# A change to a kernel

A Trainium2 kernel in Tile. Each change is traced through the code before it is run; then its result is given, and at the end why.

## The inputs

From the reference program:

~~~python
D_MODEL = 1024
BATCH = 1
SEQ = 512
DEPTH = 2
DEC_BATCH = 1
DEC_SEQ = 256
PAST_LEN = 128
N_MIXERS = 2
N_ATTN_LAYERS = (DEPTH + 1) // 2
N_CONV_LAYERS = DEPTH // 2
HEAD_DIM = 64
N_HEADS = D_MODEL // HEAD_DIM
N_KV_HEADS = N_HEADS // 4
Q_PER_KV = N_HEADS // N_KV_HEADS
WINDOW = 128
BLOCK = 128
N_BUCKETS = 32
MAX_DISTANCE = 128
CONV_WIDTH = 3
D_FF = 4 * D_MODEL
PLE_DIM = 256
EPS = 1e-6
NEG_INF = -1e30
kernel_name = "hybrid_swa_shortconv_encoder"
_drawn_inputs = setup_inputs
def setup_inputs(seed: int = 0) -> dict:
    key = jax.random.key(seed)
    ks = jax.random.split(key, 20)
    f32 = jnp.float32
    D = D_MODEL
    qkv_w = (N_HEADS + 2 * N_KV_HEADS) * HEAD_DIM
    def nrm(k, shape, scale):
        return jax.random.normal(k, shape, f32) * scale
    return {
        "x_prompt": nrm(ks[0], (BATCH, SEQ, D), 1.0),
        "x_sample": nrm(ks[1], (DEC_BATCH, DEC_SEQ, D), 1.0),
        "p_prompt": nrm(ks[2], (DEPTH, BATCH, SEQ, PLE_DIM), 1.0),
        "p_sample": nrm(ks[3], (DEPTH, DEC_BATCH, DEC_SEQ, PLE_DIM), 1.0),
        "rel_bias": nrm(ks[4], (N_BUCKETS, N_HEADS), 0.3),
        "attn_w_qkv": nrm(ks[5], (N_ATTN_LAYERS, D, qkv_w), D ** -0.5),
        "attn_w_o": nrm(ks[6], (N_ATTN_LAYERS, N_HEADS * HEAD_DIM, D), (N_HEADS * HEAD_DIM) ** -0.5),
        "attn_sink": nrm(ks[7], (N_ATTN_LAYERS, N_HEADS), 0.5),
        "conv_w_in": nrm(ks[8], (N_CONV_LAYERS, D, 3 * D), D ** -0.5),
        "conv_w": nrm(ks[9], (N_CONV_LAYERS, CONV_WIDTH, D), CONV_WIDTH ** -0.5),
        "conv_w_out": nrm(ks[10], (N_CONV_LAYERS, D, D), D ** -0.5),
        "mlp_w_up": nrm(ks[11], (DEPTH, D, D_FF), D ** -0.5),
        "mlp_w_down": nrm(ks[12], (DEPTH, D_FF, D), D_FF ** -0.5),
        "ple_w_gate": nrm(ks[13], (DEPTH, D, D), D ** -0.5),
        "ple_w_proj": nrm(ks[14], (DEPTH, PLE_DIM, D), PLE_DIM ** -0.5),
        "norm_mix": 1.0 + nrm(ks[15], (DEPTH, D), 0.05),
        "norm_mlp": 1.0 + nrm(ks[16], (DEPTH, D), 0.05),
        "norm_ple": 1.0 + nrm(ks[17], (DEPTH, D), 0.05),
        "final_norm": 1.0 + nrm(ks[18], (D,), 0.05),
    }
def setup_inputs(seed=0):
    import zlib
    import numpy as np
    out = dict(_drawn_inputs(seed))
    spreads = {}
    factors = {'attn_sink': 54.835, 'norm_ple': 6.243}
    for name, (base, spread) in spreads.items():
        noise = np.random.default_rng([zlib.crc32(name.encode()), seed]).standard_normal(out[name].shape)
        drawn = base * np.exp(spread * noise) if base else spread * noise
        out[name] = __import__('jax').numpy.asarray(drawn.astype(out[name].dtype))
    for name, factor in factors.items():
        out[name] = (out[name] * factor).astype(out[name].dtype)
    return out
~~~

## The kernel

This version passes the check below.

~~~python
from contextlib import ExitStack
import numpy as np
import concourse.bass as bass
import concourse.tile as tile
from concourse import mybir
from concourse._compat import with_exitstack
from concourse.masks import make_identity
F32 = mybir.dt.float32
F32R = mybir.dt.float32r
AF = mybir.ActivationFunctionType
ALU = mybir.AluOpType
AX = mybir.AxisListType
PSUM = bass.MemoryType.PSUM
DRAM = bass.MemoryType.DRAM
P = 128
D = 1024
KB = D // P
SEQS = (512, 256)
T = sum(SEQS)
HEADS, KV, HD = 16, 4, 64
REP = HEADS // KV
FF = 4096
PLE = 256
EPS = 1e-6
NEG = -1e30
CH = 1024
FG = 4
NG = FF // (FG * P)
SKEW = 511
@with_exitstack
def trunk_kernel(ctx: ExitStack, tc: tile.TileContext, a: dict, out: bass.AP):
    nc = tc.nc
    act, dve, pe = nc.scalar, nc.vector, nc.tensor
    const = ctx.enter_context(tc.tile_pool(name="const", bufs=1))
    main = ctx.enter_context(tc.tile_pool(name="main", bufs=1))
    slots = ctx.enter_context(tc.tile_pool(name="slots", bufs=2))
    wp = ctx.enter_context(tc.tile_pool(name="wp", bufs=2))
    stat = ctx.enter_context(tc.tile_pool(name="stat", bufs=1))
    tmp = ctx.enter_context(tc.tile_pool(name="tmp", bufs=3))
    dram = ctx.enter_context(tc.tile_pool(name="dram", bufs=1, space=DRAM))
    vec = const.tile([P, 7 * KB + 3 * KB], F32, name="vec")
    nc.scalar.dma_start(vec[:], a["vec"][:])
    def gain(i, m):
        return vec[:, i * KB + m : i * KB + m + 1]
    def tap(t, m):
        return vec[:, (7 + t) * KB + m : (7 + t) * KB + m + 1]
    sink = const.tile([P, HEADS], F32, name="sink")
    nc.scalar.dma_start(sink[:], a["sink"][:].broadcast_to([P, HEADS]))
    nsink = const.tile([P, HEADS], F32, name="nsink")
    dve.tensor_scalar(nsink[:], sink[:], -1.0, None, ALU.mult)
    ident = const.tile([P, P], F32, name="ident")
    make_identity(nc, ident[:])
    ones32 = const.tile([P, P], F32, name="ones32")
    dve.memset(ones32[:], 1.0)
    ones = const.tile([P, P], F32R, name="ones")
    dve.tensor_copy(ones[:], ones32[:])
    eps = const.tile([P, 1], F32, name="eps")
    dve.memset(eps[:], EPS)
    def split(hi, lo, src):
        act.activation(hi, src, AF.Copy)
        dve.tensor_tensor(lo, src, hi.bitcast(F32), ALU.subtract)
    def weight(src, shape, tag="", bufs=2):
        raw = wp.tile([P, CH], F32, name="wraw", bufs=3)
        nc.sync.dma_start(raw[:], src)
        hi = wp.tile([P, CH], F32R, tag="whi" + tag, name="whi", bufs=bufs)
        lo = wp.tile([P, CH], F32R, tag="wlo" + tag, name="wlo", bufs=bufs)
        split(hi[:], lo[:], raw[:])
        n0, n1 = shape
        return (
            hi[:].rearrange("p (k m) -> p k m", k=n0),
            lo[:].rearrange("p (k m) -> p k m", k=n0),
        )
    def group(ps, terms, start=True, stop=True):
        n = len(terms)
        for i, (wh, wl, xh, xl) in enumerate(terms):
            for j, (w, x) in enumerate(((wh, xh), (wh, xl), (wl, xh))):
                o = 0
                for s in SEQS:
                    pe.matmul(
                        ps[:, o : o + s],
                        lhsT=w,
                        rhs=x[:, o : o + s],
                        start=start and i == 0 and j == 0,
                        stop=stop and i == n - 1 and j == 2,
                    )
                    o += s
    def terms_of(w, xs, col=0):
        hi, lo = w
        return [
            (hi[:, k, col : col + P], lo[:, k, col : col + P], xs[:, 0, k, :], xs[:, 1, k, :])
            for k in range(hi.shape[1])
        ]
    class Norm:
        def __init__(self, i, name):
            self.i, self.name = i, name
            self.xs = slots.tile([P, 2, KB, T], F32R, tag="S", name=f"xs_{name}")
            self.acc = stat.tile([P, T], F32, tag="acc", name=f"acc_{name}")
        def block(self, m, xb):
            g = gain(self.i, m)
            hi, lo = self.xs[:, 0, m, :], self.xs[:, 1, m, :]
            act.activation(hi, xb, AF.Copy, scale=g)
            dve.scalar_tensor_tensor(lo, xb, g, hi.bitcast(F32), ALU.mult, ALU.subtract)
            self.square(m, xb)
        def square(self, m, xb):
            if m == 0:
                act.activation(self.acc[:], xb, AF.Square)
            else:
                sq = tmp.tile([P, T], F32, tag="t", name="sq")
                act.activation(sq[:], xb, AF.Square)
                dve.tensor_tensor(self.acc[:], self.acc[:], sq[:], ALU.add)
        def rstd(self, psum, tag="mm", bufs=None):
            ah = tmp.tile([P, T], F32R, tag="t", name="ah")
            al = tmp.tile([P, T], F32R, tag="t", name="al")
            split(ah[:], al[:], self.acc[:])
            ss = psum.tile([P, 1024], F32, tag=tag, name="ss", bufs=bufs)
            o = 0
            for s in SEQS:
                pe.matmul(ss[:, o : o + s], lhsT=ones[:], rhs=ah[:, o : o + s], start=True, stop=False)
                pe.matmul(ss[:, o : o + s], lhsT=ones[:], rhs=al[:, o : o + s], start=False, stop=True)
                o += s
            act.preload_act_table_set("natural_log_exp_and_others")
            v = tmp.tile([P, T], F32, tag="t", name="v")
            dve.tensor_scalar(v[:], ss[:, :T], 1.0 / D, EPS, ALU.mult, ALU.add)
            ln = tmp.tile([P, T], F32, tag="t", name="ln")
            act.activation(ln[:], ss[:, :T], AF.Ln, scale=1.0 / D, bias=eps[:])
            y = tmp.tile([P, T], F32, tag="t", name="y")
            act.activation(y[:], ln[:], AF.Exp, scale=-0.5)
            act.activation(ln[:], y[:], AF.Square)
            dve.scalar_tensor_tensor(v[:], ln[:], -0.5, v[:], ALU.mult, ALU.mult)
            r = stat.tile([P, T], F32, tag="rstd", name=f"rstd_{self.name}")
            dve.scalar_tensor_tensor(r[:], v[:], 1.5, y[:], ALU.add, ALU.mult)
            return r
    def mixer_attention():
        x = main.tile([P, KB, T], F32, tag="x", name="x_in")
        for m in range(KB):
            nc.sync.dma_start(x[:, m, :], a["x"][m])
        norm = Norm(0, "mix0")
        for m in range(KB):
            norm.block(m, x[:, m, :])
        xs = norm.xs
        with ExitStack() as s1:
            psum = s1.enter_context(tc.tile_pool(name="psA", bufs=2, space=PSUM))
            ap = s1.enter_context(tc.tile_pool(name="attn", bufs=2))
            rb = ap.tile([32, HEADS], F32, name="rb", bufs=1)
            nc.scalar.dma_start(rb[:], a["rel_bias"][:])
            oh = ap.tile([32, 512], F32, tag="L", name="oh", bufs=4)
            nc.scalar.dma_start(oh[:], a["onehot"][:])
            mk = ap.tile([HEADS, 512], F32, tag="L", name="mk", bufs=4)
            nc.scalar.dma_start(mk[:], a["mask"][:].broadcast_to([HEADS, 512]))
            bp = psum.tile([P, 512], F32, tag="O", name="bp", bufs=1)
            pe.matmul(bp[:HEADS, :], lhsT=rb[:], rhs=oh[:], start=True, stop=True)
            brow = ap.tile([HEADS, 512], F32, tag="L", name="brow", bufs=4)
            dve.tensor_tensor(brow[:], bp[:HEADS, :], mk[:], ALU.add)
            skew = dram.tile([HEADS, P * SKEW], F32, name="skew")
            nc.scalar.dma_start(
                skew[:].rearrange("h (i m) -> h i m", i=P),
                brow[:, None, :SKEW].broadcast_to([HEADS, P, SKEW]),
            )
            def project(w, xs):
                ps = psum.tile([P, 1024], F32, tag="mm", name="mm")
                group(ps, terms_of(w, xs))
                return ps
            att = slots.tile([P, 16, T], F32R, tag="S", name="att")
            khh, kll, qst = att[:, 0:4, :], att[:, 4:8, :], att[:, 8:16, :]
            kps = []
            for c in range(2):
                kps.append(project(weight(a["w_k"][c], (KB, P)), xs))
            r = norm.rstd(psum, "S", 1)
            rt = psum.tile([P, 1024], F32, tag="S", name="rt", bufs=1)
            for n in range(T // P):
                pe.transpose(rt[:, n * P : (n + 1) * P], r[:, n * P : (n + 1) * P], ident[:])
            rc = ap.tile([P, T // P], F32, name="rc", bufs=1)
            dve.tensor_copy(rc[:], rt[:, :T].rearrange("p (n t) -> p n t", n=T // P)[:, :, 0])
            for c in range(2):
                t = tmp.tile([P, T], F32, tag="t", name="kt")
                dve.tensor_tensor(t[:], kps[c][:, :T], r[:], ALU.mult)
                for j in range(2):
                    g = 2 * c + j
                    own, other = slice(64 * j, 64 * j + 64), slice(64 - 64 * j, 128 - 64 * j)
                    act.activation(khh[own, g, :], t[own, :], AF.Copy)
                    act.activation(khh[other, g, :], t[own, :], AF.Copy)
                    h = khh[own, g, :].bitcast(F32)
                    dve.tensor_tensor(kll[own, g, :], t[own, :], h, ALU.subtract)
                    dve.tensor_tensor(kll[other, g, :], t[own, :], h, ALU.subtract)
            vv = ap.tile([P, T // P, KV, 2, HD], F32R, name="vv", bufs=1)
            wv = [weight(a["w_v"][i], (4, 256)) for i in range(2)]
            for n in range(T // P):
                ps = psum.tile([P, 1024], F32, tag="mm", name="mm")
                for k in range(KB):
                    xh = xs[:, 0, k, n * P : (n + 1) * P]
                    xl = xs[:, 1, k, n * P : (n + 1) * P]
                    wh, wl = wv[k // 4][0][:, k % 4, :], wv[k // 4][1][:, k % 4, :]
                    pe.matmul(ps[:, :256], lhsT=xh, rhs=wh, start=k == 0, stop=False)
                    pe.matmul(ps[:, :256], lhsT=xh, rhs=wl, start=False, stop=False)
                    pe.matmul(ps[:, :256], lhsT=xl, rhs=wh, start=False, stop=k == KB - 1)
                src = ps[:, :256].rearrange("p (g d) -> p g d", g=KV)
                hi, lo = vv[:, n, :, 0, :], vv[:, n, :, 1, :]
                act.activation(hi, src, AF.Copy, scale=rc[:, n : n + 1])
                dve.scalar_tensor_tensor(lo, src, rc[:, n : n + 1], hi.bitcast(F32), ALU.mult, ALU.subtract)
            def queries(c):
                ps = project(weight(a["w_q"][c], (KB, P)), xs)
                t = tmp.tile([P, T], F32, tag="t", name="qt")
                dve.scalar_tensor_tensor(t[:], ps[:, :T], HD**-0.5, r[:], ALU.mult, ALU.mult)
                for j in range(2):
                    own, other = slice(64 * j, 64 * j + 64), slice(64 - 64 * j, 128 - 64 * j)
                    dst = qst[:, (2 * c + j) % 8, :]
                    act.activation(dst[own, :], t[own, :], AF.Copy)
                    dve.tensor_tensor(dst[other, :], t[own, :], dst[own, :].bitcast(F32), ALU.subtract)
            sfull = main.tile([P, KB, T], F32, tag="x", name="ao")
            def attend(g):
                bias = []
                for hp in range(2):
                    b = ap.tile([P, 2, 384], F32, name="bias", bufs=2)
                    h0 = REP * g + 2 * hp
                    win = skew[h0 : h0 + 2, P - 1 : P - 1 + P * (SKEW - 1)]
                    nc.scalar.dma_start(
                        b[:], win.rearrange("h (i m) -> i h m", i=P)[:, :, :384]
                    )
                    bias.append(b)
                lo_blk = 0
                for s in SEQS:
                    hi_blk = lo_blk + s // P
                    for n in range(lo_blk, hi_blk):
                        k0, k1 = max(n - 1, lo_blk), min(n + 1, hi_blk - 1)
                        nk = k1 - k0 + 1
                        w = nk * P
                        j0 = (k0 - n + 1) * P
                        mx = ap.tile([P, REP], F32, name="mx")
                        lg = []
                        for hp in range(2):
                            S = psum.tile([P, 2, 512], F32, tag="S", name="S", bufs=1)
                            for j in range(2):
                                q = qst[:, (REP * g + 2 * hp + j) % 8, n * P : (n + 1) * P]
                                pe.matmul(S[:, j, :w], lhsT=q, rhs=khh[:, g, k0 * P : k0 * P + w], start=True, stop=False)
                                pe.matmul(S[:, j, :w], lhsT=q, rhs=kll[:, g, k0 * P : k0 * P + w], start=False, stop=True)
                            L = ap.tile([P, 2, 384], F32, tag="L", name="L", bufs=4)
                            dve.tensor_tensor(L[:, :, :w], S[:, :, :w], bias[hp][:, :, j0 : j0 + w], ALU.add)
                            dve.tensor_reduce(mx[:, 2 * hp : 2 * hp + 2], L[:, :, :w], op=ALU.max, axis=AX.X)
                            lg.append(L)
                        hs = slice(REP * g, REP * g + REP)
                        nm = ap.tile([P, REP], F32, name="nm")
                        dve.scalar_tensor_tensor(nm[:], mx[:], -1.0, nsink[:, hs], ALU.mult, ALU.min)
                        es = ap.tile([P, REP], F32, name="es")
                        dve.tensor_tensor(es[:], sink[:, hs], nm[:], ALU.add)
                        act.activation(es[:], es[:], AF.Exp)
                        sm = ap.tile([P, REP], F32, name="sm")
                        for h in range(REP):
                            Lh = lg[h // 2][:, h % 2, :w]
                            act.activation(Lh, Lh, AF.Exp, bias=nm[:, h : h + 1], accum_out=sm[:, h : h + 1])
                        dve.tensor_tensor(sm[:], sm[:], es[:], ALU.add)
                        dve.reciprocal(sm[:], sm[:])
                        for h in range(REP):
                            Lh = lg[h // 2][:, h % 2, :w]
                            dve.tensor_scalar(Lh, Lh, sm[:, h : h + 1], None, ALU.mult)
                        O = psum.tile([P, 512], F32, tag="O", name="O", bufs=1)
                        for b in range(nk):
                            pt = psum.tile([P, 512], F32, tag="PT", name="pt", bufs=1)
                            for h in range(REP):
                                pe.transpose(
                                    pt[:, h * P : (h + 1) * P],
                                    lg[h // 2][:, h % 2, b * P : (b + 1) * P],
                                    ident[:],
                                )
                            ph = ap.tile([P, 512], F32R, name="ph", bufs=2)
                            pl = ap.tile([P, 512], F32R, name="pl", bufs=2)
                            act.activation(ph[:], pt[:], AF.Copy)
                            dve.tensor_tensor(pl[:], pt[:], ph[:].bitcast(F32), ALU.subtract)
                            v = vv[:, k0 + b, g, :, :].rearrange("p a d -> p (a d)")
                            pe.matmul(O[:], lhsT=v, rhs=ph[:], start=b == 0, stop=False)
                            pe.matmul(O[:], lhsT=v, rhs=pl[:], start=False, stop=b == nk - 1)
                        ot = ap.tile([64, 512], F32, name="ot", bufs=1)
                        act.activation(ot[:], O[64:128, :], AF.Copy)
                        for j in range(2):
                            dst = sfull[64 * j : 64 * j + 64, 2 * g : 2 * g + 2, n * P : (n + 1) * P]
                            top = O[0:64, :].rearrange("p (c j q) -> p c j q", c=2, j=2)[:, :, j, :]
                            bot = ot[:].rearrange("p (c j q) -> p c j q", c=2, j=2)[:, :, j, :]
                            dve.tensor_tensor(dst, top, bot, ALU.add)
                    lo_blk = hi_blk
            queries(0)
            queries(1)
            for g in range(KV):
                attend(g)
                if g + 1 < KV:
                    queries(2 * g + 2)
                    queries(2 * g + 3)
            aos = slots.tile([P, 2, KB, T], F32R, tag="S", name="aos")
            for m in range(KB):
                split(aos[:, 0, m, :], aos[:, 1, m, :], sfull[:, m, :])
        return aos
    aos = mixer_attention()
    psum = ctx.enter_context(tc.tile_pool(name="ps", bufs=4, space=PSUM))
    x = main.tile([P, KB, T], F32, tag="x", name="x")
    def fresh(name="mm"):
        return psum.tile([P, 1024], F32, tag="mm", name=name)
    def project_add(w, src, norm):
        for m in range(KB):
            ps = fresh()
            group(ps, terms_of(weight(w[m], (KB, P)), src))
            dve.tensor_tensor(x[:, m, :], x[:, m, :], ps[:, :T], ALU.add)
            norm.block(m, x[:, m, :])
    def mlp(l, norm, nxt):
        xs = norm.xs
        ga = slots.tile([P, 2, 2, FG, T], F32R, tag="S", name=f"act{l}")
        r = None
        for gi in range(NG + 1):
            if gi < NG:
                for f in range(FG):
                    ps = fresh()
                    group(ps, terms_of(weight(a["up"][l, gi * FG + f], (KB, P)), xs))
                    if r is None:
                        r = norm.rstd(psum)
                    t = tmp.tile([P, T], F32, tag="t", name="u")
                    dve.scalar_tensor_tensor(t[:], ps[:, :T], 0.0, r[:], ALU.max, ALU.mult)
                    act.activation(t[:], t[:], AF.Square)
                    split(ga[:, gi % 2, 0, f, :], ga[:, gi % 2, 1, f, :], t[:])
            if gi > 0:
                src = ga[:, (gi - 1) % 2]
                for j in range(KB // 2):
                    w = weight(a["down"][l, (gi - 1) * (KB // 2) + j], (FG, 256))
                    for i in range(2):
                        m = 2 * j + i
                        ps = fresh()
                        group(ps, terms_of(w, src, col=i * P))
                        dve.tensor_tensor(x[:, m, :], x[:, m, :], ps[:, :T], ALU.add)
                        if gi == NG:
                            nxt.block(m, x[:, m, :])
    def ple_inputs(l):
        pr = pp_pool.tile([P, 2, T], F32, tag="p", name="praw", bufs=1)
        nc.sync.dma_start(pr[:], a["p"][l])
        ps = pp_pool.tile([P, 2, 2, T], F32R, tag="ps", name="psplit", bufs=1)
        split(ps[:, 0], ps[:, 1], pr[:])
        return ps
    def ple(l, norm, nxt):
        ps = ple_inputs(l)
        r = None
        for m in range(KB):
            if m % 4 == 0:
                wpj = weight(a["proj"][l, m // 4], (2, 512))
            gp, pp = fresh("gate"), None
            group(gp, terms_of(weight(a["gate"][l, m], (KB, P)), norm.xs))
            if r is None:
                r = norm.rstd(psum)
            pp = fresh("proj")
            group(pp, terms_of(wpj, ps, col=(m % 4) * P))
            t = tmp.tile([P, T], F32, tag="t", name="gt")
            dve.tensor_tensor(t[:], gp[:, :T], r[:], ALU.mult)
            act.activation(t[:], t[:], AF.Sigmoid)
            dve.tensor_tensor(t[:], pp[:, :T], t[:], ALU.mult)
            dve.tensor_tensor(x[:, m, :], x[:, m, :], t[:], ALU.add)
            if hasattr(nxt, "xs"):
                nxt.block(m, x[:, m, :])
            else:
                nxt.square(m, x[:, m, :])
    def mixer_conv(norm, nxt):
        ys = slots.tile([P, 2, KB, T], F32R, tag="S", name="ys")
        r = None
        Z = T + 3
        with tc.tile_pool(name="cv", bufs=2) as cv:
            for m in range(KB):
                cp, up, bp = fresh("c"), None, None
                group(cp, terms_of(weight(a["w_in"][KB + m], (KB, P)), norm.xs))
                if r is None:
                    r = norm.rstd(psum)
                    r2 = cv.tile([P, T], F32, name="rstd2", bufs=1)
                    act.activation(r2[:], r[:], AF.Square)
                up = fresh("u")
                group(up, terms_of(weight(a["w_in"][2 * KB + m], (KB, P)), norm.xs))
                c = tmp.tile([P, T], F32, tag="t", name="c")
                dve.tensor_tensor(c[:], cp[:, :T], r2[:], ALU.mult)
                z = cv.tile([P, Z], F32, name="z")
                y = cv.tile([P, Z], F32, name="y")
                s0, s1 = SEQS
                for o in (0, s0 + 1, T + 2):
                    nc.gpsimd.memset(z[:, o : o + 1], 0.0)
                dve.tensor_tensor(z[:, 1 : 1 + s0], c[:, :s0], up[:, :s0], ALU.mult)
                dve.tensor_tensor(z[:, s0 + 2 : T + 2], c[:, s0:], up[:, s0:T], ALU.mult)
                n = T + 1
                dve.tensor_scalar(y[:, :n], z[:, 0:n], tap(0, m), None, ALU.mult)
                dve.scalar_tensor_tensor(y[:, :n], z[:, 1 : 1 + n], tap(1, m), y[:, :n], ALU.mult, ALU.add)
                dve.scalar_tensor_tensor(y[:, :n], z[:, 2 : 2 + n], tap(2, m), y[:, :n], ALU.mult, ALU.add)
                bp = fresh("b")
                group(bp, terms_of(weight(a["w_in"][m], (KB, P)), norm.xs))
                b = tmp.tile([P, T], F32, tag="t", name="b")
                dve.tensor_tensor(b[:], bp[:, :T], r[:], ALU.mult)
                dve.tensor_tensor(b[:, :s0], b[:, :s0], y[:, :s0], ALU.mult)
                dve.tensor_tensor(b[:, s0:], b[:, s0:], y[:, s0 + 1 : n], ALU.mult)
                split(ys[:, 0, m, :], ys[:, 1, m, :], b[:])
        project_add(a["w_out"], ys, nxt)
    class Last(Norm):
        def __init__(self):
            self.i, self.name = 6, "final"
            self.acc = stat.tile([P, T], F32, tag="acc", name="acc_final")
    pp_pool = ctx.enter_context(tc.tile_pool(name="pp", bufs=1))
    for m in range(KB):
        nc.sync.dma_start(x[:, m, :], a["x"][m])
    n1 = Norm(2, "mlp0")
    project_add(a["w_o"], aos, n1)
    n2 = Norm(4, "ple0")
    mlp(0, n1, n2)
    n3 = Norm(1, "mix1")
    ple(0, n2, n3)
    n4 = Norm(3, "mlp1")
    mixer_conv(n3, n4)
    n5 = Norm(5, "ple1")
    mlp(1, n4, n5)
    n6 = Last()
    ple(1, n5, n6)
    r = n6.rstd(psum)
    for m in range(KB):
        o = tmp.tile([P, T], F32, tag="t", name="o")
        dve.scalar_tensor_tensor(o[:], x[:, m, :], gain(6, m), r[:], ALU.mult, ALU.mult)
        nc.sync.dma_start(out[m], o[:])
def _t5_onehot():
    steps = np.array([1, 2, 3, 4, 5, 6, 7, 8, 12, 16, 23, 32, 46, 64, 91])
    rel = np.arange(512) - 255
    n = np.abs(rel)
    bucket = np.where(rel > 0, 16, 0) + (n[:, None] >= steps[None, :]).sum(1)
    inside = n <= 128
    onehot = np.zeros((32, 512), np.float32)
    onehot[bucket[inside], np.nonzero(inside)[0]] = 1.0
    mask = np.where(inside, 0.0, NEG).astype(np.float32)[None, :]
    return onehot, mask
def _layout(i):
    c = np.ascontiguousarray
    f = {k: np.asarray(v) for k, v in i.items()}
    def cols(w):
        k, m = w.shape
        return c(w.reshape(k // P, P, m // P, P).transpose(2, 1, 0, 3).reshape(m // P, P, k))
    def rows(w, n, step):
        k, m = w.shape
        g = k // (n * P)
        return c(
            w.reshape(g, n, P, m // step, step).transpose(0, 3, 2, 1, 4).reshape(g * (m // step), P, n * step)
        )
    qkv = f["attn_w_qkv"][0]
    x = np.concatenate([f["x_prompt"][0].T, f["x_sample"][0].T], 1)
    p = [
        np.concatenate([f["p_prompt"][l, 0].T, f["p_sample"][l, 0].T], 1).reshape(2, P, T).transpose(1, 0, 2)
        for l in range(2)
    ]
    vecs = [*f["norm_mix"], *f["norm_mlp"], *f["norm_ple"], f["final_norm"], *f["conv_w"][0]]
    onehot, mask = _t5_onehot()
    return {
        "x": c(x.reshape(KB, P, T)),
        "p": c(np.stack(p)),
        "vec": c(np.concatenate([v.reshape(KB, P).T for v in vecs], 1)),
        "sink": c(f["attn_sink"]),
        "rel_bias": c(f["rel_bias"]),
        "onehot": onehot,
        "mask": mask,
        "w_q": cols(qkv[:, : HEADS * HD]),
        "w_k": cols(qkv[:, HEADS * HD : (HEADS + KV) * HD]),
        "w_v": rows(qkv[:, (HEADS + KV) * HD :], 4, 256),
        "w_o": cols(f["attn_w_o"][0]),
        "w_in": cols(f["conv_w_in"][0]),
        "w_out": cols(f["conv_w_out"][0]),
        "up": c(np.stack([cols(w) for w in f["mlp_w_up"]])),
        "down": c(np.stack([rows(w, FG, 256) for w in f["mlp_w_down"]])),
        "gate": c(np.stack([cols(w) for w in f["ple_w_gate"]])),
        "proj": c(np.stack([rows(w, 2, 512) for w in f["ple_w_proj"]])),
    }
def kernel(**inputs):
    import concourse.bacc as _bacc
    from concourse.bass_utils import run_bass_kernel_spmd as _run
    nc = _bacc.Bacc("TRN2", target_bir_lowering=False, num_devices=1)
    arrays, args = {}, {}
    for name, v in _layout(inputs).items():
        arrays[f"in_{name}"] = v
        args[name] = nc.dram_tensor(f"in_{name}", v.shape, mybir.dt.from_np(v.dtype), kind="ExternalInput").ap()
    out = nc.dram_tensor("out", (KB, P, T), F32, kind="ExternalOutput").ap()
    with tile.TileContext(nc) as tc:
        trunk_kernel(tc, args, out)
    r = _run(nc, [arrays], core_ids=[0])
    y = r.results[0]["out"].reshape(D, T)
    s0 = SEQS[0]
    return np.ascontiguousarray(y[:, :s0].T)[None], np.ascontiguousarray(y[:, s0:].T)[None]
~~~

## The check

Each version is built for the chip and then run in the instruction-level simulator with its race detector on. The run must end, and the outputs must be finite and agree with the reference within bounds. A version can fail by a data race, a semaphore race, a deadlock, NaN or inf, wrong values, a read of memory that it has not written, or a refusal by the build. The simulator fills memory that was never written with NaN and refuses most reads of bytes that still belong to an earlier tile. Tile gives a tile its slot at its first write; tiles of one tag take their slots in the order in which the code first writes them, while other ready work may be reordered; a deadlock over slots is found when the kernel is built.

## Change 1, to the kernel above

~~~diff
--- before.py
+++ after.py
@@ -24,9 +24,11 @@
 EPS = 1e-6
 NEG = -1e30
 CH = 1024
+BM, BS, BO, BT, BL = 1, 2, 2, 2, 4
 FG = 4
 NG = FF // (FG * P)
 SKEW = 511
+BACC = dict(dynamic_dma_scratch_size=1024)
 @with_exitstack
 def trunk_kernel(ctx: ExitStack, tc: tile.TileContext, a: dict, out: bass.AP):
     nc = tc.nc
@@ -46,8 +48,6 @@
         return vec[:, (7 + t) * KB + m : (7 + t) * KB + m + 1]
     sink = const.tile([P, HEADS], F32, name="sink")
     nc.scalar.dma_start(sink[:], a["sink"][:].broadcast_to([P, HEADS]))
-    nsink = const.tile([P, HEADS], F32, name="nsink")
-    dve.tensor_scalar(nsink[:], sink[:], -1.0, None, ALU.mult)
     ident = const.tile([P, P], F32, name="ident")
     make_identity(nc, ident[:])
     ones32 = const.tile([P, P], F32, name="ones32")
@@ -70,20 +70,19 @@
             hi[:].rearrange("p (k m) -> p k m", k=n0),
             lo[:].rearrange("p (k m) -> p k m", k=n0),
         )
-    def group(ps, terms, start=True, stop=True):
+    def group(ps, terms, tokens=T):
         n = len(terms)
         for i, (wh, wl, xh, xl) in enumerate(terms):
             for j, (w, x) in enumerate(((wh, xh), (wh, xl), (wl, xh))):
-                o = 0
-                for s in SEQS:
+                for o in range(0, tokens, 512):
+                    e = min(o + 512, tokens)
                     pe.matmul(
-                        ps[:, o : o + s],
+                        ps[:, o:e],
                         lhsT=w,
-                        rhs=x[:, o : o + s],
-                        start=start and i == 0 and j == 0,
-                        stop=stop and i == n - 1 and j == 2,
+                        rhs=x[:, o:e],
+                        start=i == 0 and j == 0,
+                        stop=i == n - 1 and j == 2,
                     )
-                    o += s
     def terms_of(w, xs, col=0):
         hi, lo = w
         return [
@@ -91,6 +90,8 @@
             for k in range(hi.shape[1])
         ]
     class Norm:
+        n = T
+        rtag = "rstd"
         def __init__(self, i, name):
             self.i, self.name = i, name
             self.xs = slots.tile([P, 2, KB, T], F32R, tag="S", name=f"xs_{name}")
@@ -106,57 +107,79 @@
                 act.activation(self.acc[:], xb, AF.Square)
             else:
                 sq = tmp.tile([P, T], F32, tag="t", name="sq")
-                act.activation(sq[:], xb, AF.Square)
-                dve.tensor_tensor(self.acc[:], self.acc[:], sq[:], ALU.add)
+                act.activation(sq[:, : self.n], xb, AF.Square)
+                dve.tensor_tensor(self.acc[:], self.acc[:], sq[:, : self.n], ALU.add)
         def rstd(self, psum, tag="mm", bufs=None):
-            ah = tmp.tile([P, T], F32R, tag="t", name="ah")
-            al = tmp.tile([P, T], F32R, tag="t", name="al")
-            split(ah[:], al[:], self.acc[:])
+            n = self.n
+            def fp(name, dt=F32):
+                return tmp.tile([P, T], dt, tag="t", name=name)[:, :n]
+            ah, al = fp("ah", F32R), fp("al", F32R)
+            split(ah, al, self.acc[:])
             ss = psum.tile([P, 1024], F32, tag=tag, name="ss", bufs=bufs)
-            o = 0
-            for s in SEQS:
-                pe.matmul(ss[:, o : o + s], lhsT=ones[:], rhs=ah[:, o : o + s], start=True, stop=False)
-                pe.matmul(ss[:, o : o + s], lhsT=ones[:], rhs=al[:, o : o + s], start=False, stop=True)
-                o += s
+            for o in range(0, n, 512):
+                e = min(o + 512, n)
+                pe.matmul(ss[:, o:e], lhsT=ones[:], rhs=ah[:, o:e], start=True, stop=False)
+                pe.matmul(ss[:, o:e], lhsT=ones[:], rhs=al[:, o:e], start=False, stop=True)
             act.preload_act_table_set("natural_log_exp_and_others")
-            v = tmp.tile([P, T], F32, tag="t", name="v")
-            dve.tensor_scalar(v[:], ss[:, :T], 1.0 / D, EPS, ALU.mult, ALU.add)
-            ln = tmp.tile([P, T], F32, tag="t", name="ln")
-            act.activation(ln[:], ss[:, :T], AF.Ln, scale=1.0 / D, bias=eps[:])
-            y = tmp.tile([P, T], F32, tag="t", name="y")
-            act.activation(y[:], ln[:], AF.Exp, scale=-0.5)
-            act.activation(ln[:], y[:], AF.Square)
-            dve.scalar_tensor_tensor(v[:], ln[:], -0.5, v[:], ALU.mult, ALU.mult)
-            r = stat.tile([P, T], F32, tag="rstd", name=f"rstd_{self.name}")
-            dve.scalar_tensor_tensor(r[:], v[:], 1.5, y[:], ALU.add, ALU.mult)
+            v, ln, y = fp("v"), fp("ln"), fp("y")
+            dve.tensor_scalar(v, ss[:, :n], 1.0 / D, EPS, ALU.mult, ALU.add)
+            act.activation(ln, ss[:, :n], AF.Ln, scale=1.0 / D, bias=eps[:])
+            act.activation(y, ln, AF.Exp, scale=-0.5)
+            act.activation(ln, y, AF.Square)
+            dve.scalar_tensor_tensor(v, ln, -0.5, v, ALU.mult, ALU.mult)
+            r = stat.tile([P, n], F32, tag=self.rtag, name=f"rstd_{self.name}")
+            dve.scalar_tensor_tensor(r[:], v, 1.5, y, ALU.add, ALU.mult)
             return r
+    pj = [dram.tile([KB, P, T], F32, name=f"pj{l}") for l in range(2)]
+    def load_inputs(l):
+        halves = []
+        for k in range(2):
+            t = tmp.tile([P, T], F32, tag="t", name="p")
+            nc.sync.dma_start(t[:], a["p"][l, :, k, :])
+            halves.append(t)
+        ps = main.tile([P, 2, 2, T], F32R, tag="p", name=f"p{l}")
+        for k in range(2):
+            split(ps[:, 0, k, :], ps[:, 1, k, :], halves[k][:])
+        return ps
+    def project_inputs(l, ps, w, q, psum):
+        for i in range(4):
+            o = psum.tile([P, 1024], F32, tag="mm", name="pj")
+            group(o, terms_of(w, ps, col=i * P))
+            t = tmp.tile([P, T], F32, tag="t", name="pjs")
+            act.activation(t[:], o[:, :T], AF.Copy)
+            nc.sync.dma_start(pj[l][4 * q + i], t[:])
     def mixer_attention():
+        s1, s2 = ExitStack(), ExitStack()
+        psum = s2.enter_context(tc.tile_pool(name="psK", bufs=3, space=PSUM))
+        wpj = weight(a["proj"][0, 0], (2, 512))
+        p0 = load_inputs(0)
         x = main.tile([P, KB, T], F32, tag="x", name="x_in")
+        wk = [weight(a["w_k"][0], (KB, P))]
         for m in range(KB):
             nc.sync.dma_start(x[:, m, :], a["x"][m])
+        project_inputs(0, p0, wpj, 0, psum)
         norm = Norm(0, "mix0")
         for m in range(KB):
             norm.block(m, x[:, m, :])
         xs = norm.xs
-        with ExitStack() as s1:
-            psum = s1.enter_context(tc.tile_pool(name="psA", bufs=2, space=PSUM))
+        with s1:
             ap = s1.enter_context(tc.tile_pool(name="attn", bufs=2))
             rb = ap.tile([32, HEADS], F32, name="rb", bufs=1)
             nc.scalar.dma_start(rb[:], a["rel_bias"][:])
-            oh = ap.tile([32, 512], F32, tag="L", name="oh", bufs=4)
+            oh = ap.tile([32, 512], F32, tag="L", name="oh", bufs=BL)
             nc.scalar.dma_start(oh[:], a["onehot"][:])
-            mk = ap.tile([HEADS, 512], F32, tag="L", name="mk", bufs=4)
+            mk = ap.tile([HEADS, 512], F32, tag="L", name="mk", bufs=BL)
             nc.scalar.dma_start(mk[:], a["mask"][:].broadcast_to([HEADS, 512]))
-            bp = psum.tile([P, 512], F32, tag="O", name="bp", bufs=1)
+            bp = psum.tile([P, 512], F32, tag="S", name="bp", bufs=2)
             pe.matmul(bp[:HEADS, :], lhsT=rb[:], rhs=oh[:], start=True, stop=True)
-            brow = ap.tile([HEADS, 512], F32, tag="L", name="brow", bufs=4)
+            brow = ap.tile([HEADS, 512], F32, tag="L", name="brow", bufs=BL)
             dve.tensor_tensor(brow[:], bp[:HEADS, :], mk[:], ALU.add)
             skew = dram.tile([HEADS, P * SKEW], F32, name="skew")
             nc.scalar.dma_start(
                 skew[:].rearrange("h (i m) -> h i m", i=P),
                 brow[:, None, :SKEW].broadcast_to([HEADS, P, SKEW]),
             )
-            def project(w, xs):
+            def project(w, xs, psum):
                 ps = psum.tile([P, 1024], F32, tag="mm", name="mm")
                 group(ps, terms_of(w, xs))
                 return ps
@@ -164,28 +187,33 @@
             khh, kll, qst = att[:, 0:4, :], att[:, 4:8, :], att[:, 8:16, :]
             kps = []
             for c in range(2):
-                kps.append(project(weight(a["w_k"][c], (KB, P)), xs))
-            r = norm.rstd(psum, "S", 1)
-            rt = psum.tile([P, 1024], F32, tag="S", name="rt", bufs=1)
+                if c:
+                    wk.append(weight(a["w_k"][c], (KB, P)))
+                kps.append(project(wk[c], xs, psum))
+            r = norm.rstd(psum)
+            rc = ap.tile([P, T // P], F32, name="rc", bufs=1)
             for n in range(T // P):
-                pe.transpose(rt[:, n * P : (n + 1) * P], r[:, n * P : (n + 1) * P], ident[:])
-            rc = ap.tile([P, T // P], F32, name="rc", bufs=1)
-            dve.tensor_copy(rc[:], rt[:, :T].rearrange("p (n t) -> p n t", n=T // P)[:, :, 0])
+                rt = psum.tile([P, 512], F32, tag="S", name="rt", bufs=2)
+                pe.transpose(rt[:, :P], r[:, n * P : (n + 1) * P], ident[:])
+                dve.tensor_copy(rc[:, n : n + 1], rt[:, 0:1])
             for c in range(2):
                 t = tmp.tile([P, T], F32, tag="t", name="kt")
                 dve.tensor_tensor(t[:], kps[c][:, :T], r[:], ALU.mult)
+                hi = tmp.tile([P, T], F32R, tag="t", name="kh")
+                lo = tmp.tile([P, T], F32R, tag="t", name="kl")
+                split(hi[:], lo[:], t[:])
                 for j in range(2):
-                    g = 2 * c + j
-                    own, other = slice(64 * j, 64 * j + 64), slice(64 - 64 * j, 128 - 64 * j)
-                    act.activation(khh[own, g, :], t[own, :], AF.Copy)
-                    act.activation(khh[other, g, :], t[own, :], AF.Copy)
-                    h = khh[own, g, :].bitcast(F32)
-                    dve.tensor_tensor(kll[own, g, :], t[own, :], h, ALU.subtract)
-                    dve.tensor_tensor(kll[other, g, :], t[own, :], h, ALU.subtract)
+                    for dst, part in ((khh, hi), (kll, lo)):
+                        for i in range(2):
+                            nc.sync.dma_start(
+                                dst[64 * i : 64 * i + 64, 2 * c + j, :].bitcast(F32),
+                                part[64 * j : 64 * j + 64, :].bitcast(F32),
+                            )
+            project_inputs(0, p0, weight(a["proj"][0, 1], (2, 512)), 1, psum)
             vv = ap.tile([P, T // P, KV, 2, HD], F32R, name="vv", bufs=1)
             wv = [weight(a["w_v"][i], (4, 256)) for i in range(2)]
             for n in range(T // P):
-                ps = psum.tile([P, 1024], F32, tag="mm", name="mm")
+                ps = psum.tile([P, 512], F32, tag="S", name="vp", bufs=2)
                 for k in range(KB):
                     xh = xs[:, 0, k, n * P : (n + 1) * P]
                     xl = xs[:, 1, k, n * P : (n + 1) * P]
@@ -197,15 +225,21 @@
                 hi, lo = vv[:, n, :, 0, :], vv[:, n, :, 1, :]
                 act.activation(hi, src, AF.Copy, scale=rc[:, n : n + 1])
                 dve.scalar_tensor_tensor(lo, src, rc[:, n : n + 1], hi.bitcast(F32), ALU.mult, ALU.subtract)
+            s2.close()
+            psum = s1.enter_context(tc.tile_pool(name="psA", bufs=BM, space=PSUM))
             def queries(c):
-                ps = project(weight(a["w_q"][c], (KB, P)), xs)
+                ps = project(weight(a["w_q"][c], (KB, P)), xs, psum)
                 t = tmp.tile([P, T], F32, tag="t", name="qt")
                 dve.scalar_tensor_tensor(t[:], ps[:, :T], HD**-0.5, r[:], ALU.mult, ALU.mult)
+                hi = tmp.tile([P, T], F32R, tag="t", name="qh")
+                lo = tmp.tile([P, T], F32R, tag="t", name="ql")
+                split(hi[:], lo[:], t[:])
                 for j in range(2):
-                    own, other = slice(64 * j, 64 * j + 64), slice(64 - 64 * j, 128 - 64 * j)
-                    dst = qst[:, (2 * c + j) % 8, :]
-                    act.activation(dst[own, :], t[own, :], AF.Copy)
-                    dve.tensor_tensor(dst[other, :], t[own, :], dst[own, :].bitcast(F32), ALU.subtract)
+                    for i, part in enumerate((hi, lo)):
+                        nc.sync.dma_start(
+                            qst[64 * i : 64 * i + 64, (2 * c + j) % 8, :].bitcast(F32),
+                            part[64 * j : 64 * j + 64, :].bitcast(F32),
+                        )
             sfull = main.tile([P, KB, T], F32, tag="x", name="ao")
             def attend(g):
                 bias = []
@@ -228,20 +262,29 @@
                         mx = ap.tile([P, REP], F32, name="mx")
                         lg = []
                         for hp in range(2):
-                            S = psum.tile([P, 2, 512], F32, tag="S", name="S", bufs=1)
+                            L = ap.tile([P, 2, 384], F32, tag="L", name="L", bufs=BL)
                             for j in range(2):
-                                q = qst[:, (REP * g + 2 * hp + j) % 8, n * P : (n + 1) * P]
-                                pe.matmul(S[:, j, :w], lhsT=q, rhs=khh[:, g, k0 * P : k0 * P + w], start=True, stop=False)
-                                pe.matmul(S[:, j, :w], lhsT=q, rhs=kll[:, g, k0 * P : k0 * P + w], start=False, stop=True)
-                            L = ap.tile([P, 2, 384], F32, tag="L", name="L", bufs=4)
-                            dve.tensor_tensor(L[:, :, :w], S[:, :, :w], bias[hp][:, :, j0 : j0 + w], ALU.add)
-                            dve.tensor_reduce(mx[:, 2 * hp : 2 * hp + 2], L[:, :, :w], op=ALU.max, axis=AX.X)
+                                h = REP * g + 2 * hp + j
+                                S = psum.tile([P, 512], F32, tag="S", name="S", bufs=BS)
+                                q = qst[:, h % 8, n * P : (n + 1) * P]
+                                pe.matmul(S[:, :w], lhsT=q, rhs=khh[:, g, k0 * P : k0 * P + w], start=True, stop=False)
+                                pe.matmul(S[:, :w], lhsT=q, rhs=kll[:, g, k0 * P : k0 * P + w], start=False, stop=True)
+                                dve.tensor_tensor_reduce(
+                                    L[:, j, :w],
+                                    S[:, :w],
+                                    bias[hp][:, j, j0 : j0 + w],
+                                    1.0,
+                                    sink[:, h : h + 1],
+                                    ALU.add,
+                                    ALU.max,
+                                    accum_out=mx[:, 2 * hp + j : 2 * hp + j + 1],
+                                )
                             lg.append(L)
                         hs = slice(REP * g, REP * g + REP)
                         nm = ap.tile([P, REP], F32, name="nm")
-                        dve.scalar_tensor_tensor(nm[:], mx[:], -1.0, nsink[:, hs], ALU.mult, ALU.min)
+                        dve.tensor_scalar(nm[:], mx[:], -1.0, None, ALU.mult)
                         es = ap.tile([P, REP], F32, name="es")
-                        dve.tensor_tensor(es[:], sink[:, hs], nm[:], ALU.add)
+                        dve.tensor_tensor(es[:], sink[:, hs], mx[:], ALU.subtract)
                         act.activation(es[:], es[:], AF.Exp)
                         sm = ap.tile([P, REP], F32, name="sm")
                         for h in range(REP):
@@ -252,9 +295,9 @@
                         for h in range(REP):
                             Lh = lg[h // 2][:, h % 2, :w]
                             dve.tensor_scalar(Lh, Lh, sm[:, h : h + 1], None, ALU.mult)
-                        O = psum.tile([P, 512], F32, tag="O", name="O", bufs=1)
+                        O = psum.tile([P, 512], F32, tag="O", name="O", bufs=BO)
                         for b in range(nk):
-                            pt = psum.tile([P, 512], F32, tag="PT", name="pt", bufs=1)
+                            pt = psum.tile([P, 512], F32, tag="PT", name="pt", bufs=BT)
                             for h in range(REP):
                                 pe.transpose(
                                     pt[:, h * P : (h + 1) * P],
@@ -283,12 +326,16 @@
                 if g + 1 < KV:
                     queries(2 * g + 2)
                     queries(2 * g + 3)
+            p1 = load_inputs(1)
+            for q in range(2):
+                project_inputs(1, p1, weight(a["proj"][1, q], (2, 512)), q, psum)
             aos = slots.tile([P, 2, KB, T], F32R, tag="S", name="aos")
             for m in range(KB):
                 split(aos[:, 0, m, :], aos[:, 1, m, :], sfull[:, m, :])
         return aos
     aos = mixer_attention()
     psum = ctx.enter_context(tc.tile_pool(name="ps", bufs=4, space=PSUM))
+    late = ctx.enter_context(tc.tile_pool(name="late", bufs=1))
     x = main.tile([P, KB, T], F32, tag="x", name="x")
     def fresh(name="mm"):
         return psum.tile([P, 1024], F32, tag="mm", name=name)
@@ -324,33 +371,52 @@
                         dve.tensor_tensor(x[:, m, :], x[:, m, :], ps[:, :T], ALU.add)
                         if gi == NG:
                             nxt.block(m, x[:, m, :])
-    def ple_inputs(l):
-        pr = pp_pool.tile([P, 2, T], F32, tag="p", name="praw", bufs=1)
-        nc.sync.dma_start(pr[:], a["p"][l])
-        ps = pp_pool.tile([P, 2, 2, T], F32R, tag="ps", name="psplit", bufs=1)
-        split(ps[:, 0], ps[:, 1], pr[:])
-        return ps
-    def ple(l, norm, nxt):
-        ps = ple_inputs(l)
+    def gate_block(l, m, w, xs, r, o, n, nxt):
+        gp = fresh("gate")
+        group(gp, terms_of(w, xs[:, :, :, o : o + n]), n)
+        if r is None:
+            r = nxt.prev.rstd(psum)
+        pr = late.tile([P, T], F32, tag="pj", name="pr", bufs=3)
+        nc.sync.dma_start(pr[:, :n], pj[l][m, :, o : o + n])
+        t = tmp.tile([P, T], F32, tag="t", name="gt")
+        dve.tensor_tensor(t[:, :n], gp[:, :n], r[:, o : o + n], ALU.mult)
+        act.activation(t[:, :n], t[:, :n], AF.Sigmoid)
+        dve.tensor_tensor(t[:, :n], pr[:, :n], t[:, :n], ALU.mult)
+        xb = x[:, m, o : o + n]
+        dve.tensor_tensor(xb, xb, t[:, :n], ALU.add)
+        return r
+    def ple(norm, nxt):
         r = None
+        nxt.prev = norm
         for m in range(KB):
-            if m % 4 == 0:
-                wpj = weight(a["proj"][l, m // 4], (2, 512))
-            gp, pp = fresh("gate"), None
-            group(gp, terms_of(weight(a["gate"][l, m], (KB, P)), norm.xs))
-            if r is None:
-                r = norm.rstd(psum)
-            pp = fresh("proj")
-            group(pp, terms_of(wpj, ps, col=(m % 4) * P))
-            t = tmp.tile([P, T], F32, tag="t", name="gt")
-            dve.tensor_tensor(t[:], gp[:, :T], r[:], ALU.mult)
-            act.activation(t[:], t[:], AF.Sigmoid)
-            dve.tensor_tensor(t[:], pp[:, :T], t[:], ALU.mult)
-            dve.tensor_tensor(x[:, m, :], x[:, m, :], t[:], ALU.add)
-            if hasattr(nxt, "xs"):
-                nxt.block(m, x[:, m, :])
+            r = gate_block(0, m, weight(a["gate"][0, m], (KB, P)), norm.xs, r, 0, T, nxt)
+            nxt.block(m, x[:, m, :])
+    def last_ple(norm):
+        r = None
+        held = slots.tile([P, 2, KB - 2, CH], F32R, tag="S", name="gw")
+        ws = []
+        for m in range(KB):
+            if m < 2:
+                w = weight(a["gate"][1, m], (KB, P))
             else:
-                nxt.square(m, x[:, m, :])
+                raw = wp.tile([P, CH], F32, name="wraw", bufs=3)
+                nc.sync.dma_start(raw[:], a["gate"][1, m])
+                split(held[:, 0, m - 2, :], held[:, 1, m - 2, :], raw[:])
+                w = tuple(held[:, i, m - 2, :].rearrange("p (k m) -> p k m", k=KB) for i in range(2))
+            ws.append(w)
+        o = 0
+        for s in SEQS:
+            fin = Last(o, s)
+            fin.prev = norm
+            for m in range(KB):
+                r = gate_block(1, m, ws[m], norm.xs, r, o, s, fin)
+                fin.square(m, x[:, m, o : o + s])
+            rf = fin.rstd(psum)
+            for m in range(KB):
+                y = tmp.tile([P, T], F32, tag="t", name="o")
+                dve.scalar_tensor_tensor(y[:, :s], x[:, m, o : o + s], gain(6, m), rf[:], ALU.mult, ALU.mult)
+                nc.sync.dma_start(out[m, :, o : o + s], y[:, :s])
+            o += s
     def mixer_conv(norm, nxt):
         ys = slots.tile([P, 2, KB, T], F32R, tag="S", name="ys")
         r = None
@@ -387,10 +453,9 @@
                 split(ys[:, 0, m, :], ys[:, 1, m, :], b[:])
         project_add(a["w_out"], ys, nxt)
     class Last(Norm):
-        def __init__(self):
-            self.i, self.name = 6, "final"
-            self.acc = stat.tile([P, T], F32, tag="acc", name="acc_final")
-    pp_pool = ctx.enter_context(tc.tile_pool(name="pp", bufs=1))
+        def __init__(self, o, n):
+            self.i, self.name, self.n, self.rtag = 6, f"final{o}", n, f"rstd{o}"
+            self.acc = stat.tile([P, n], F32, tag="acc", name=f"acc_final{o}")
     for m in range(KB):
         nc.sync.dma_start(x[:, m, :], a["x"][m])
     n1 = Norm(2, "mlp0")
@@ -398,18 +463,12 @@
     n2 = Norm(4, "ple0")
     mlp(0, n1, n2)
     n3 = Norm(1, "mix1")
-    ple(0, n2, n3)
+    ple(n2, n3)
     n4 = Norm(3, "mlp1")
     mixer_conv(n3, n4)
     n5 = Norm(5, "ple1")
     mlp(1, n4, n5)
-    n6 = Last()
-    ple(1, n5, n6)
-    r = n6.rstd(psum)
-    for m in range(KB):
-        o = tmp.tile([P, T], F32, tag="t", name="o")
-        dve.scalar_tensor_tensor(o[:], x[:, m, :], gain(6, m), r[:], ALU.mult, ALU.mult)
-        nc.sync.dma_start(out[m], o[:])
+    last_ple(n5)
 def _t5_onehot():
     steps = np.array([1, 2, 3, 4, 5, 6, 7, 8, 12, 16, 23, 32, 46, 64, 91])
     rel = np.arange(512) - 255
@@ -462,7 +521,7 @@
 def kernel(**inputs):
     import concourse.bacc as _bacc
     from concourse.bass_utils import run_bass_kernel_spmd as _run
-    nc = _bacc.Bacc("TRN2", target_bir_lowering=False, num_devices=1)
+    nc = _bacc.Bacc("TRN2", target_bir_lowering=False, num_devices=1, **BACC)
     arrays, args = {}, {}
     for name, v in _layout(inputs).items():
         arrays[f"in_{name}"] = v
~~~

### Trace

1. The diff, hunk by hunk.
- Constants `BM, BS, BO, BT, BL`, and `BACC` with a 1024-byte DMA scratch.
- `nsink` is removed.
- `group` takes `tokens` and cuts at 512 columns.
- `Norm` gains `n` and `rtag`, and `rstd` works on `n` columns.
- DRAM tiles `pj0` and `pj1`, `load_inputs` (main tag `p`, tmp tag `t`), `project_inputs` (PSUM tag `mm`).
- `mixer_attention`: pool `psK` then `psA`; `bp`, `rt` and `vp` move to tag `S`; K and Q halves are placed by DMA.
- `attend`: one `S` bank per head, with `tensor_tensor_reduce` seeded by `sink`.
- Pool `late`; `gate_block`, `ple`, and `last_ple` with the held weights `gw`; `Last` per sequence.

2. `group`: for tokens 768 the ranges are 0:512 and 512:768, equal to the old SEQS cuts. For 512 there is one range, for 256 the range 0:256. Each stays in one 2 KiB bank, and each bank's first matmul has `start`. Closed.

3. SBUF, in bytes.
- const: 320+64+512+512+512+32 = 1952.
- main: x 24576 + p 12288 = 36864.
- slots: 2×49152 = 98304; `gw` is 2·6·1024·4 = 49152, so no growth.
- wp: 3×4096 + 4×4096 = 28672.
- stat: 3072+3072+2048+1024 = 9216. tmp: 9216. These six sum to 184224.
- attn: 64+12288+32+12288+6144+256+8192+2048 = 41312.

The total is 225536. Active space is 229376; with the scratch at 1024 instead of 16384, about 228,200 remain, so about 2,650 bytes are free. With the former scratch it would not fit, so `BACC` matters, and it is passed to `Bacc`. The later phase holds late 9216 and cv about 15.5 KB in place of 41312. No DMA is issued on gpsimd in the kernel, so the small software ring has no user.

4. PSUM banks. `psK`: mm 3×2 + S 2×1 = 8. `psA`: mm 1×2 + S 2 + O 2 + PT 2 = 8. `ps`: 4×2 = 8. `s2.close()` comes before `psA` opens, and the attention pool opened between them is SBUF. All three fit exactly.

5. Do the `mm` slots of `psK` lock up? The writes go pj×4, K0, K1, ss, pj×4. At `r = norm.rstd(psum)` K0 and K1 hold two slots and `ss` takes the third. `ss` is freed by the `v` and `ln` reads, and K0 and K1 by the `kt` multiplies, which come before the second `project_inputs`. No cycle.

6. Tag `t`, three slots. `rstd` writes ah, al, v, ln, y: ah and al end at the matmuls, leaving v, ln, y. K block: kt, kh, kl; kt ends after `split`, and kh and kl after the four DMAs each. `load_inputs` holds two halves until the split. Every later first write waits only on earlier readers.

7. Tags `whi`/`wlo`, two slots: proj0, wk0, wk1, proj1, wv0, wv1, then queries. wk1 needs proj0 released, whose reader `project_inputs(0, p0, wpj, 0, psum)` is earlier in code; proj1 needs wk0's matmuls, also earlier. In `last_ple` m=0 and m=1 take both slots for the whole phase, and no weight follows, since m≥2 go to `held`. Closed.

8. Tag `S` of slots: xs_ple1 stays live, and `gw` takes the slot of act1, whose last reads are the down matmuls in `mlp(1, ...)`. xs_mlp1 is done before xs_ple1 is first written. No lock.

9. Do `pj0` and `pj1` share one bufs=1 slot? They carry no tag, and their names differ. The code sets `tag=` explicitly wherever differently named tiles should share (`tag="acc"`, `tag=self.rtag`), which agrees with untagged names being separate.

10. K placement: block c holds head 2c in rows 0-63 and 2c+1 in rows 64-127. `dst[64*i...,2*c+j]` from `part[64*j...]` fills both halves with head 2c+j, for hi and lo. Q: i=0 puts hi in rows 0-63, i=1 lo in 64-127. Contracting with duplicated K gives (hi+lo)·K. Formerly j=1 had the halves exchanged, with the same sum. Indices 0..7 wrap with `% 8`; g=0 uses 0-3, g=1 uses 4-7, g=2 again 0-3 after attend(0).

11. Are those DMAs legal? They are on sync, SBUF to SBUF, both sides bitcast to F32, so there is no cast; the Trainium skill ties a casting DMA, a float32r destination included, to GpSimd. The bytes were rounded to F32R by `split` before. Whether a builder check objects to an F32-typed writer of an F32R operand is not shown.

12. `tensor_tensor_reduce`: in0 in PSUM, in1 in SBUF. The Trainium skill allows at most one PSUM tensor input, so this holds. Output `L[:, j, :w]` is SBUF; `sink[:, h:h+1]` is a [P,1] operand; `mx` columns 2hp+j run 0..3, all written. With the initial value `sink`, mx = max(sink, logits). Then nm = -mx, es = exp(sink-mx) ≤ 1, and every exp argument is ≤ 0, so the large sinks cannot overflow. `nsink` has no remaining reader. bias slices j0: 0 or 128, w 256 or 384, end ≤ 384.

13. `rt`: r is alike on all partitions, so column 0 of each transpose holds r of block n; rc columns 0..5 are all written before `vv`.

14. Projections: `a["p"][l, :, k, :]` is [P,768]; proj block q, column i gives output 4q+i, written to `pj[l][4 * q + i]` and read as `pj[l][m, :, o:o+n]`. All eight are stored in the attention phase. DRAM ordering rests on dependency tracking through the tile, and the store-load pair gets a semaphore wait. p1 reuses main tag `p` after p0's last matmul, which is earlier.

15. `last_ple`: first pass o=0, s=512; r comes from n5 over 768 columns at m=0, before `fin.square` first writes acc_final0 into the single `acc` slot, so the slot frees. Second pass o=512, s=256; acc_final512 waits for the rstd of pass one. rf uses `rstd0` and `rstd512`, so r on `rstd` survives. Output columns 0:512 and 512:768 are written for all m, and `prev` is set before use in both callers.

16. No certain fault stands. The riskiest new accesses are the F32-bitcast DMAs into `khh` and `qst` and the pointer-seeded reduction; `split(hi[:], lo[:], t[:])` and the full set of `mx` columns close them as far as the lines show. The tight SBUF total and a builder objection are the residual risks. The forecast is a pass.

Verdict before the run: it passes the check (chance of passing: 75 in 100).

### Result

The version passed the check.

## Why change 1 passed

A near version deadlocked:

~~~text
DeadlockException: Deadlock detected!
Tile bias_1296 (needed by I-1297, InstDMACopy from kernel.py::242) is waiting for a slot of tag 'bias' (without tag= or offset=, a tile's tag is its name) of pool 'attn' (bufs=2); all of that tag's slots are held by bias_776, bias_778.
Tile mm_300 (needed by I-301, InstMatmult from kernel.py::79) is waiting for a slot of tag 'mm' (without tag= or offset=, a tile's tag is its name) of pool 'psA' (bufs=1); all of that tag's slots are held by mm_245.
[cut]
~~~

From that version to this one (the hunks that bear on the fault; 3 others are left out):

~~~diff
--- before.py
+++ after.py
@@ -150,6 +150,6 @@
             nc.sync.dma_start(pj[l][4 * q + i], t[:])
     def mixer_attention():
-        s1 = ExitStack()
-        psum = s1.enter_context(tc.tile_pool(name="psA", bufs=BM, space=PSUM))
+        s1, s2 = ExitStack(), ExitStack()
+        psum = s2.enter_context(tc.tile_pool(name="psK", bufs=3, space=PSUM))
         wpj = weight(a["proj"][0, 0], (2, 512))
         p0 = load_inputs(0)
@@ -190,9 +190,9 @@
                 if c:
                     wk.append(weight(a["w_k"][c], (KB, P)))
-                kps.append(project(wk[c], xs))
+                kps.append(project(wk[c], xs, psum))
             r = norm.rstd(psum)
             rc = ap.tile([P, T // P], F32, name="rc", bufs=1)
             for n in range(T // P):
-                rt = psum.tile([P, 512], F32, tag="S", name="rt", bufs=BS)
+                rt = psum.tile([P, 512], F32, tag="S", name="rt", bufs=2)
                 pe.transpose(rt[:, :P], r[:, n * P : (n + 1) * P], ident[:])
                 dve.tensor_copy(rc[:, n : n + 1], rt[:, 0:1])
@@ -224,13 +226,19 @@
                 act.activation(hi, src, AF.Copy, scale=rc[:, n : n + 1])
                 dve.scalar_tensor_tensor(lo, src, rc[:, n : n + 1], hi.bitcast(F32), ALU.mult, ALU.subtract)
+            s2.close()
+            psum = s1.enter_context(tc.tile_pool(name="psA", bufs=BM, space=PSUM))
             def queries(c):
-                ps = project(weight(a["w_q"][c], (KB, P)), xs)
+                ps = project(weight(a["w_q"][c], (KB, P)), xs, psum)
                 t = tmp.tile([P, T], F32, tag="t", name="qt")
                 dve.scalar_tensor_tensor(t[:], ps[:, :T], HD**-0.5, r[:], ALU.mult, ALU.mult)
+                hi = tmp.tile([P, T], F32R, tag="t", name="qh")
+                lo = tmp.tile([P, T], F32R, tag="t", name="ql")
+                split(hi[:], lo[:], t[:])
                 for j in range(2):
-                    own, other = slice(64 * j, 64 * j + 64), slice(64 - 64 * j, 128 - 64 * j)
-                    dst = qst[:, (2 * c + j) % 8, :]
-                    act.activation(dst[own, :], t[own, :], AF.Copy)
-                    dve.tensor_tensor(dst[other, :], t[own, :], dst[own, :].bitcast(F32), ALU.subtract)
+                    for i, part in enumerate((hi, lo)):
+                        nc.sync.dma_start(
+                            qst[64 * i : 64 * i + 64, (2 * c + j) % 8, :].bitcast(F32),
+                            part[64 * j : 64 * j + 64, :].bitcast(F32),
+                        )
             sfull = main.tile([P, KB, T], F32, tag="x", name="ao")
             def attend(g):
~~~

The easiest place to break is the K projection. `kps.append(project(wk[c], xs, psum))` runs twice before `r = norm.rstd(psum)`, and both results stay unread until `dve.tensor_tensor(t[:], kps[c][:, :T], r[:], ALU.mult)`. That multiply needs `r`, and `r` needs `ss`, which is also of tag `mm`. So three `mm` tiles are live at once. The line that supplies them is `tile_pool(name="psK", bufs=3, space=PSUM)`: 3×2 banks plus two for `S` make all 8.

The near version took the same tiles from `psA` with one `mm` slot. The message says `mm_300` waits while `mm_245` holds it. These are K1 and K0, the first tiles named `mm` (the projections are named `pj`): tiles and instructions share one count, and the 54 ids between the two are K0's 48 matmuls and the three tiles and three instructions of K1's `weight`. K0 is released only after its multiply by `r`; `ss` comes after K1 in the tag; K1 waits for K0. The `bias_1296` wait is likely downstream: `attend` cannot proceed without K.

One slot is enough in the later `psA`, opened after `s2.close()`, because each `queries(c)` result is read by its own multiply, and each `project_inputs` tile by its own copy, before the next. The original kernel had two `mm` slots and put `ss` in tag `S`. The rule, slots given at first write in code order, comes from the stated check; the message shows only the wait and the holder.

On a chip. No chip run of this version is shown, and a pass in the simulator leaves that open.

The trace in hindsight. Step 5 decided it: it listed the write order, counted K0, K1 and `ss` as three live tiles, and showed the releases come before the second `project_inputs`. One detail of step 1 is false: `rt` did not move to tag `S`, since the original already had `tag="S", name="rt", bufs=1`; it shrank to 512 columns and was given two slots. Nothing later rests on that. The recount agrees: 184224 + 41312 = 225536 bytes, about 2,650 below about 228,200, and 8 banks in each PSUM pool.

Step 9 inferred from explicit `tag=` uses that `pj0` and `pj1` are separate; the near message states it, "a tile's tag is its name". Step 11 left the builder's view of the F32-bitcast DMAs open; the pass settles that for the build and simulator. Step 3 assumed what `dynamic_dma_scratch_size=1024` reserves; the pass shows only that the kernel fits. Step 16 named other accesses as riskiest, though the near failure lay in step 5's place.

To carry over. When a change moves a statistic's PSUM tile into the tag of results that wait for that statistic, count the tiles of the tag written before the first release and compare with the tag's `bufs`.
